# A change to a kernel

A Trainium2 kernel in Tile. Each change is traced through the code before it is run; then its result is given, and at the end why.

## The inputs

From the reference program:

~~~python
D_MODEL = 1024
BATCH = 1
SEQ = 1024
DEPTH = 2
EPS = 1e-6
GRID_W = 64
D_MIX = D_MODEL
HEAD_DIM = 64
ATT_HEADS = (D_MIX // 2) // HEAD_DIM
ATT_KV_HEADS = 2
ATT_GROUP = ATT_HEADS // ATT_KV_HEADS
ATT_WIDTH = ATT_HEADS * HEAD_DIM
KV_WIDTH = ATT_KV_HEADS * HEAD_DIM
ATT_SCALE = HEAD_DIM ** -0.5
Q_BLOCK = 128
ROPE_THETA = 10000.0
ROPE_AXIS_DIM = HEAD_DIM // 2
HGRN_WIDTH = D_MIX // 4
HGRN_DK = 64
HGRN_DV = 64
HGRN_HEADS = HGRN_WIDTH // HGRN_DV
HGRN_CHUNK = 16
CONV_WIDTH = D_MIX - ATT_WIDTH - HGRN_WIDTH
CONV_KERNEL = 31
CONV_PAD = (CONV_KERNEL - 1) // 2
D_FF = 4 * D_MODEL
IN_COLS = ATT_WIDTH + 2 * KV_WIDTH + 5 * HGRN_WIDTH + 2 * CONV_WIDTH
kernel_name = "hybrid_parallel_heads_encoder"
_drawn_inputs = setup_inputs
def setup_inputs(seed: int = 0) -> dict:
    key = jax.random.key(seed)
    ks = jax.random.split(key, 16)
    n = lambda k, shape: jax.random.normal(k, shape, jnp.float32)
    return {
        "x": n(ks[0], (BATCH, SEQ, D_MODEL)),
        "w_in": n(ks[1], (DEPTH, D_MODEL, IN_COLS)) * D_MODEL ** -0.5,
        "w_out": n(ks[2], (DEPTH, D_MIX, D_MODEL)) * D_MIX ** -0.5,
        "norm_mix": 1.0 + 0.05 * n(ks[3], (DEPTH, D_MODEL)),
        "norm_mlp": 1.0 + 0.05 * n(ks[4], (DEPTH, D_MODEL)),
        "q_norm": 1.0 + 0.05 * n(ks[5], (DEPTH, HEAD_DIM)),
        "k_norm": 1.0 + 0.05 * n(ks[6], (DEPTH, HEAD_DIM)),
        "hgrn_lb_fwd": 0.5 * n(ks[7], (DEPTH, HGRN_WIDTH)),
        "hgrn_lb_bwd": 0.5 * n(ks[8], (DEPTH, HGRN_WIDTH)),
        "hgrn_norm": 1.0 + 0.05 * n(ks[9], (DEPTH, HGRN_WIDTH)),
        "conv_w": n(ks[10], (DEPTH, CONV_KERNEL, CONV_WIDTH)) * CONV_KERNEL ** -0.5,
        "conv_b": 0.02 * n(ks[11], (DEPTH, CONV_WIDTH)),
        "conv_ln_g": 1.0 + 0.05 * n(ks[12], (DEPTH, CONV_WIDTH)),
        "conv_ln_b": 0.02 * n(ks[13], (DEPTH, CONV_WIDTH)),
        "w_mlp_in": n(ks[14], (DEPTH, D_MODEL, D_FF)) * D_MODEL ** -0.5,
        "w_mlp_out": n(ks[15], (DEPTH, D_FF, D_MODEL)) * D_FF ** -0.5,
    }
def setup_inputs(seed=0):
    import zlib
    import numpy as np
    out = dict(_drawn_inputs(seed))
    spreads = {}
    factors = {'q_norm': 8.0, 'k_norm': 8.0, 'hgrn_norm': 2.9, 'conv_b': 3.613, 'conv_ln_b': 7.071}
    for name, (base, spread) in spreads.items():
        noise = np.random.default_rng([zlib.crc32(name.encode()), seed]).standard_normal(out[name].shape)
        drawn = base * np.exp(spread * noise) if base else spread * noise
        out[name] = __import__('jax').numpy.asarray(drawn.astype(out[name].dtype))
    for name, factor in factors.items():
        out[name] = (out[name] * factor).astype(out[name].dtype)
    return out
~~~

## The kernel

This version passes the check below. Parts that the changes do not touch are left out, as marked.

~~~python
from contextlib import ExitStack
import numpy as np
import concourse.bass as bass
import concourse.tile as tile
from concourse import mybir
from concourse._compat import with_exitstack
F32 = mybir.dt.float32
F32R = mybir.dt.float32r
I32 = mybir.dt.int32
U8 = mybir.dt.uint8
AF = mybir.ActivationFunctionType
ALU = mybir.AluOpType
AX = mybir.AxisListType
P = 128
L = 1024
DM = 1024
KT = DM // P
DFF = 4096
DEPTH = 2
ZT = 20
EPS = 1e-6
CK = 31
CPAD = 15
LEVELS = (2, 4, 8, 16, 32, 64)
NPAIR = DFF // P // 2
SG = 4
ZORDER = (16, 18, 17, 19, 6, 10, 12, 14, 8, 5, 4, 0, 1, 2, 3, 7, 11, 13, 15, 9)
PAR = {}
_n = 0
for _name, _w in (
    ("nmix", 8), ("nmlp", 8), ("qn", 1), ("kn", 1), ("lbf", 2), ("lbb", 2), ("hn", 2),
    ("cw", 2 * CK), ("cb", 2), ("lg", 2), ("lb", 2),
):
    PAR[_name] = (_n, _w)
    _n += _w
NPAR = _n
@with_exitstack
def tile_hybrid_trunk(
    ctx: ExitStack,
    tc: tile.TileContext,
    xin: bass.AP,
    w_in: bass.AP,
    w_out: bass.AP,
    w1: bass.AP,
    w2: bass.AP,
    par_d: bass.AP,
    const_d: bass.AP,
    rope_d: bass.AP,
    mask_d: bass.AP,
    out: bass.AP,
):
    nc = tc.nc
    cnt = [0]
    def nm(s):
        cnt[0] += 1
        return f"{s}_{cnt[0]}"
    class Pool:
        def __init__(self, name, side="left", space=None):
            self.st = ExitStack()
            kw = {} if space is None else {"space": space}
            if space is None:
                kw["side"] = side
            self.p = self.st.enter_context(tc.tile_pool(name=nm(name), bufs=1, **kw))
        def t(self, shape, tag, bufs=1, dt=F32):
            return self.p.tile(list(shape), dt, tag=tag, name=nm(tag), bufs=bufs)
        def close(self):
            self.st.close()
    dram = Pool("dram", space=bass.MemoryType.DRAM)
    psum = Pool("psum", space=bass.MemoryType.PSUM)
    cst = Pool("cst")
    wp = Pool("wp")
    sp_ = Pool("sp")
    for p in (dram, psum, cst, wp, sp_):
        ctx.callback(p.close)
    mixd = dram.t([4, P, L], "mixd")
    xd = dram.t([KT, P, L], "xd")
    qd = dram.t([4, P, L], "qd")
    kd = dram.t([P, L], "kd")
    gd = dram.t([2, P, L], "gd")
    xmd = dram.t([KT, P, L], "xmd")
    ad = dram.t([DFF // P, P, L], "ad")
    def ps2():
        return psum.t([P, 2, 512], "S2", bufs=2)
    def psc():
        return psum.t([P, 512], "c", bufs=2)
    def pse():
        return psum.t([P, 512], "e", bufs=2)
    def tmp(shape=(P, L), dt=F32):
        return sp_.t(shape, "tmp", bufs=4, dt=dt)
    def x8(shape=(P, L), dt=F32):
        return sp_.t(shape, "x8", bufs=8, dt=dt)
    par = cst.t([P, DEPTH, NPAR], "par")
    cons = cst.t([P, 260], "cons")
    masks = cst.t([P, len(LEVELS), P], "masks", dt=U8)
    ident = cons[:, 0:128]
    hsel = cons[:, 128:130]
    ones = cons[:, 130:131]
    mean_w = cons[:, 131:132]
    same_head = cons[:, 132:260]
    def pv(l, name, i=0, w=1):
        o, n = PAR[name]
        return par[:, l, o + i : o + i + w]
    lbt = cst.t([P, DEPTH, 2, 2], "lbt")
    oml = cst.t([P, DEPTH, 2, 2], "oml")
    e_ = cst.t([P, DEPTH, 2, 2], "lbe")
    m_ = cst.t([P, 2, 2], "lbm")
    def lower_bounds():
        lbv = [
            par[:, l, PAR["lbf"][0] : PAR["lbf"][0] + 4].rearrange("p (a b) -> p a b", a=2) for l in range(DEPTH)
        ]
        nc.vector.tensor_tensor(m_, lbv[0], lbv[1], op=ALU.max)
        for l in range(DEPTH):
            nc.vector.tensor_tensor(e_[:, l], lbv[l], m_, op=ALU.subtract)
        nc.scalar.activation(e_, e_, AF.Exp)
        nc.vector.tensor_tensor(m_, e_[:, 0], e_[:, 1], op=ALU.add)
        nc.vector.reciprocal(m_, m_)
        for l in range(DEPTH):
            nc.vector.tensor_tensor(e_[:, l], e_[:, l], m_, op=ALU.mult)
        nc.vector.tensor_tensor(lbt[:, 0], e_[:, 0], e_[:, 0], op=ALU.subtract)
        nc.vector.tensor_tensor(m_, e_[:, 0], e_[:, 1], op=ALU.add)
        nc.vector.tensor_tensor(lbt[:, 1], m_, e_[:, 0], op=ALU.subtract)
        nc.vector.tensor_scalar(oml, lbt, -1.0, 1.0, op0=ALU.mult, op1=ALU.add)
    def rstd(src, n, scale):
        a = cst.t([P, 16], "nwa", bufs=2)[:, :n]
        y = cst.t([P, 16], "nwy", bufs=3)[:, :n]
        t = cst.t([P, 16], "nwt", bufs=2)[:, :n]
        nc.vector.tensor_scalar(a, src, scale, EPS, op0=ALU.mult, op1=ALU.add)
        nc.vector.tensor_scalar(y.bitcast(I32), a.bitcast(I32), -0.5, 1597463007.0, op0=ALU.mult, op1=ALU.add)
        for _ in range(3):
            nc.vector.scalar_tensor_tensor(t, y, -0.5, y, op0=ALU.mult, op1=ALU.mult)
            nc.vector.tensor_tensor(t, t, a, op=ALU.mult)
            nc.vector.scalar_tensor_tensor(y, t, 1.5, y, op0=ALU.add, op1=ALU.mult)
        return y
    def tok_sums(dst, src, rhs):
        n = rhs.shape[1]
        for tt in range(8):
            nc.tensor.matmul(
                dst[:, tt * n : (tt + 1) * n], src[:, tt * P : (tt + 1) * P], rhs, start=True, stop=True
            )
    def widen(compact, heads):
        w = tmp((P, 8, heads, P // heads))
        nc.scalar.activation(
            w,
            compact.rearrange("p (a b) -> p a b", b=heads).unsqueeze(3).to_broadcast([P, 8, heads, P // heads]),
            AF.Copy,
        )
        return w.rearrange("p a b c -> p a (b c)")
    def flip(w, half):
        b = pse()
        for q in range(4):
            nc.tensor.transpose(b[:, q * P : (q + 1) * P], w[:, half * 4 + q], ident)
        return b
    wsrc, wready = [], []
    for l in range(DEPTH):
        wsrc += [(w_in[l, c], nc.vector) for c in ZORDER]
        wsrc += [(w_out[l, j], nc.gpsimd) for j in range(KT)]
    def wnext(ahead=2):
        wahead(ahead + 1)
        return wready.pop(0)
    def wahead(n):
        while wsrc and len(wready) < n:
            wready.append(wtile(*wsrc.pop(0)))
    def wtile(src, eng):
        raw = wp.t([P, 1024], "raw", bufs=2)
        nc.sync.dma_start(raw, src)
        hi = wp.t([P, 1024], "whi", bufs=3, dt=F32R)
        lo = wp.t([P, 1024], "wlo", bufs=3, dt=F32R)
        nc.scalar.activation(hi, raw, AF.Copy)
        eng.tensor_tensor(lo, raw, hi.bitcast(F32), op=ALU.subtract)
        return hi, lo
    def split(x, hi, lo, g=None, eng=nc.vector):
        if g is None:
            nc.scalar.activation(hi, x, AF.Copy)
            eng.tensor_tensor(lo, x, hi.bitcast(F32), op=ALU.subtract)
        else:
            nc.scalar.activation(hi, x, AF.Copy, scale=g)
            nc.vector.scalar_tensor_tensor(lo, x, g, hi.bitcast(F32), op0=ALU.mult, op1=ALU.subtract)
    def dense(*a):
        drain(dense_steps(*a))
    def dense_steps(zp, whi, wlo, xs, order=range(KT)):
        order = list(order)
        for k in order:
            wh = whi[:, k * P : (k + 1) * P]
# ... lines 184 to 186 left out
            for w, xx, first, last in ((wh, xh, f, False), (wh, xl, False, False), (wl, xh, False, z)):
                for h in range(2):
                    nc.tensor.matmul(
                        zp[h] if type(zp) is list else zp[:, h, :], w, xx[:, h * 512 : (h + 1) * 512], start=first, stop=last
                    )
            yield
    def norm_stats(ssq):
        sp = pse()
        tok_sums(sp, ssq, ones)
        rc = cst.t([P, 8], "Rc", bufs=2)
        nc.vector.tensor_copy(rc, rstd(sp[:, 0:8], 8, 1.0 / DM))
        w = widen(rc, 1)
        rb = sp_.t([P, L], "Rb")
        for h in range(2):
            nc.scalar.activation(rb[:, h * 512 : (h + 1) * 512], flip(w, h), AF.Copy)
        return rc, rb
    class Norm:
        def __init__(self, gain):
            self.xs, self.gain, self.order, self.sums = [None] * KT, gain, [], 0
            self.ssq = tmp()
        def add(self, k, x, sq=True):
            xh = xsp.t([P, L], "xs", bufs=16, dt=F32R)
            xl = xsp.t([P, L], "xs", bufs=16, dt=F32R)
            split(x, xh, xl, self.gain(k))
            self.xs[k] = (xh, xl)
            self.order.append(k)
            if sq:
                self.square(x)
        def square(self, x, eng=nc.gpsimd):
            if self.sums == 0:
                nc.scalar.activation(self.ssq, x, AF.Square)
            else:
                sq = tmp()
                nc.scalar.activation(sq, x, AF.Square)
                eng.tensor_tensor(self.ssq, self.ssq, sq, op=ALU.add)
            self.sums += 1
        def done(self):
            self.rc, self.rb = norm_stats(self.ssq)
            return self.rc, self.rb
    def halves(t):
        return t[:, 0:512], t[:, 512:1024]
    def drain(gen):
        for _ in gen:
            pass
    xsp = Pool("xs")
    norm = Norm(lambda k: pv(0, "nmix", k))
    xk = [x8() for _ in range(KT)]
    for k in range(KT):
        if k < 2:
            wready.append(wtile(*wsrc.pop(0)))
            nc.sync.dma_start(*((par, par_d) if k == 0 else (cons, const_d)))
        nc.sync.dma_start(xk[k], xin[k])
        norm.add(k, xk[k], sq=False)
    for k in range(KT):
        norm.square(xk[k], nc.vector)
    lower_bounds()
    for l in range(DEPTH):
        src_d = xin if l == 0 else xd
        xs = norm.xs
        hg = Pool("hg", side="right")
        zcols = list(ZORDER)
        def norm_now(got=[]):
            if not got:
                got.append(norm.done())
            return got[0]
        def zsteps(col, then):
            assert zcols.pop(0) == col
            whi, wlo = wnext()
            if col == ZORDER[2]:
                zp = [psc(), psc()]
            else:
                zp = ps2()
            yield from dense_steps(zp, whi, wlo, xs, norm.order)
            then(zp if type(zp) is list else zp.rearrange("p a b -> p (a b)"))
            yield
        def ztile(col):
            got = []
            drain(zsteps(col, got.append))
            return got[0]
        def evac(zp, dst):
            rb = norm_now()[1]
            if type(zp) is list:
                for o, z, b in zip(halves(dst), zp, halves(rb)):
                    nc.vector.tensor_tensor(o, z, b, op=ALU.mult)
            else:
                nc.vector.tensor_tensor(dst, zp, rb, op=ALU.mult)
        us = []
        def conv_in(i):
            a, s, got = tmp(), tmp(), []
            yield from zsteps(16 + i, got.append)
            for k, _ in enumerate(zsteps(18 + i, got.append)):
                if k == (4 if l == 0 else 0):
                    norm_now()
                yield
            evac(got[0], a)
            evac(got[1], s)
            nc.scalar.activation(s, s, AF.Sigmoid)
            u = x8()
            nc.gpsimd.tensor_tensor(u, a, s, op=ALU.mult)
            us.append(u)
        def conv(i):
            u = us[i]
            y = x8()
            wof = PAR["cw"][0] + i * CK
            nc.vector.tensor_scalar(
                y, u, par[:, l, wof + CPAD : wof + CPAD + 1], pv(l, "cb", i), op0=ALU.mult, op1=ALU.add
            )
            for tap in range(CK):
# ... lines 295 to 301 left out
                )
                yield
            ys.append(y)
        def conv_all():
            yield from conv(0)
            yield from conv(1)
            yield from conv_tail(ys)
        ys = []
        def conv_tail(ys):
            both = tmp()
            nc.gpsimd.tensor_tensor(both, ys[0], ys[1], op=ALU.add)
            yield
            sp = pse()
            tok_sums(sp, both, mean_w)
# ... lines 316 to 318 left out
            for h in range(2):
                b = flip(w, h)
                for y in ys:
                    sl = y[:, h * 512 : (h + 1) * 512]
                    nc.vector.tensor_tensor(sl, sl, b, op=ALU.subtract)
            sq = []
            for y in ys:
                q = tmp()
                nc.scalar.activation(q, y, AF.Square)
                sq.append(q)
            nc.gpsimd.tensor_tensor(sq[0], sq[0], sq[1], op=ALU.add)
            yield
            sp = pse()
            tok_sums(sp, sq[0], mean_w)
# ... lines 333 to 338 left out
            for i, y in enumerate(ys):
                s = tmp()
                nc.gpsimd.tensor_scalar(y, y, pv(l, "lg", i), pv(l, "lb", i), op0=ALU.mult, op1=ALU.add)
                nc.scalar.activation(s, y, AF.Sigmoid)
                nc.gpsimd.tensor_tensor(s, s, y, op=ALU.mult)
                nc.sync.dma_start(mixd[2 + i], s)
        class Hgrn:
            def __init__(self, ls, mid=lambda: None):
                self.ls = ls
                X = self.X = hg.t([P, 4, L], "X")
                T = self.T = hg.t([P, 2, L], "T")
# ... lines 350 to 415 left out
            def scores(self, lev):
                X = self.X
# ... lines 418 to 448 left out
            def core(self):
# ... lines 450 to 482 left out
                for d in range(2):
                    U = pse()
# ... lines 485 to 536 left out
                for h in range(2):
                    sl = o[:, h * 512 : (h + 1) * 512]
                    nc.vector.tensor_tensor(sl, sl, flip(w, h), op=ALU.mult)
                nc.sync.dma_start(mixd[ls], o)
                yield
        drain(conv_in(0))
        drain(conv_in(1))
        cg = conv_all()
        rc, rb = norm_now()
        if l == 0:
            mraw = x8((P, len(LEVELS), P))
            nc.sync.dma_start(mraw, mask_d)
            nc.vector.tensor_copy(masks, mraw)
        h0 = Hgrn(0)
        ropeC = x8()
        ropeS = x8()
        nc.sync.dma_start(ropeC, rope_d[0])
        nc.sync.dma_start(ropeS, rope_d[1])
        swap = [(i + 16) % 32 for i in range(32)]
        def rope(x):
            sh = tmp()
            nc.vector.stream_shuffle(sh, x, swap)
            nc.gpsimd.tensor_tensor(x, x, ropeC, op=ALU.mult)
            nc.vector.tensor_tensor(sh, sh, ropeS, op=ALU.mult)
            nc.vector.tensor_tensor(x, x, sh, op=ALU.add)
        VS = []
        def vpart(zp):
            v = tmp()
            evac(zp, v)
            yield
            VS[:] = [x8((P, 8, P), dt=F32R) for _ in range(2)]
            for hf in range(2):
                vp = pse()
# ... lines 570 to 573 left out
                for g in range(2):
                    hi = VS[g][:, hf * 4 : hf * 4 + 4, 0:64]
                    nc.scalar.activation(hi, vp[:, :, 64 * g : 64 * g + 64], AF.Copy)
                    nc.vector.tensor_tensor(
                        VS[g][:, hf * 4 : hf * 4 + 4, 64:128], vp[:, :, 64 * g : 64 * g + 64], hi.bitcast(F32),
                        op=ALU.subtract,
                    )
        def kpart(zp):
            kz = tmp()
            evac(zp, kz)
            sq = tmp()
            nc.scalar.activation(sq, kz, AF.Square)
            yield
            sp = pse()
            tok_sums(sp, sq, hsel)
            krw = widen(rstd(sp[:, 0:16], 16, 1.0 / 64), 2)
            nc.gpsimd.tensor_scalar(kz, kz, pv(l, "kn"), 0.0, op0=ALU.mult, op1=ALU.add)
            rope(kz)
            for h in range(2):
                sl = kz[:, h * 512 : (h + 1) * 512]
                nc.vector.tensor_tensor(sl, sl, flip(krw, h), op=ALU.mult)
            nc.sync.dma_start(kd, kz)
        r2 = cst.t([P, 8], "r2")
        nc.vector.tensor_tensor(r2, rc, rc, op=ALU.mult)
        nqc = cst.t([P, 4, 16], "nqc")
        def qpart(zp, j):
            qz = tmp()
            sq = tmp()
            nc.scalar.activation(sq, zp, AF.Square)
            nc.scalar.activation(qz, zp, AF.Copy, scale=pv(l, "qn"))
            yield
            sp = pse()
            tok_sums(sp, sq, hsel)
# ... lines 607 to 615 left out
            rope(qz)
            nc.sync.dma_start(qd[j], qz)
        def qkv():
            rest = []
            def start(part):
                rest.append(part)
                next(part)
            for col, part in [(5, vpart), (4, kpart)] + [(j, lambda zp, j=j: qpart(zp, j)) for j in range(4)]:
                for k, _ in enumerate(zsteps(col, lambda zp: start(part(zp)))):
                    if k == 2 and rest:
                        drain(rest.pop(0))
                    yield
            drain(rest.pop(0))
        qg = qkv()
# ... lines 630 to 632 left out
        drain(qg)
        while not ys[1:]:
            next(cg)
        KH, KL = [], []
        def keys(g):
            kk = tmp()
            nc.sync.dma_start(kk[0:64], kd[64 * g : 64 * g + 64])
            nc.sync.dma_start(kk[64:128], kd[64 * g : 64 * g + 64])
            kh = x8(dt=F32R)
            kl = x8(dt=F32R)
            split(kk, kh, kl)
            KH.append(kh)
            KL.append(kl)
        units = [(h, half, qt) for h in range(8) for half in range(2) for qt in range(4)]
        QSs, Ps, PTs, mrs = {}, {}, {}, {}
        def att_query(hf):
            h, half, _ = units[hf * 4]
            j, hh = h // 2, h % 2
            qq, QS = halves(x8()) if hf == 0 else (tmp((P, 512)), None)
            for r in range(2):
                nc.sync.dma_start(
                    qq[64 * r : 64 * r + 64], qd[j, 64 * hh : 64 * hh + 64, half * 512 : half * 512 + 512]
                )
            QS = ap_.t([P, 512], "QS", bufs=2, dt=F32R) if QS is None else QS.bitcast(F32R)
            nc.scalar.activation(QS, qq, AF.Copy)
            eng = nc.gpsimd if hf > 1 else nc.vector
            eng.tensor_tensor(QS[64:128], qq[64:128], QS[64:128].bitcast(F32), op=ALU.subtract)
            QSs[hf] = QS
        def att_scores(u):
            h, half, qt = units[u]
            j, hh, g = h // 2, h % 2, h // 4
            S = ps2()
            qs = QSs[u // 4][:, qt * P : (qt + 1) * P]
            for kk, first in ((KH[g], True), (KL[g], False)):
                for hb in range(2):
                    nc.tensor.matmul(
                        S[:, hb, :], qs, kk[:, hb * 512 : (hb + 1) * 512], start=first, stop=not first
                    )
            mx = cst.t([P, 4], "mx", bufs=4)
            ci = (half * 4 + qt) * 2 + hh
            if u == 0:
                Pt = x8((P, 2, 512))
            elif u == 1:
                Pt = hg.t([P, 2, 512], "m4", bufs=5)
            else:
# ... lines 678 to 682 left out
            nc.vector.reciprocal(mx[:, 3:4], mx[:, 2:3])
            nc.gpsimd.tensor_scalar(Pt, Pt, mx[:, 3:4], 0.0, op0=ALU.mult, op1=ALU.add)
            Ps[u] = Pt
        att_query(0)
# ... lines 687 to 693 left out
        def att_flip(u, hb):
# ... lines 695 to 703 left out
            lo = pl[:, :, (u % 2) * P : (u % 2 + 1) * P]
            src = t.rearrange("p (a b) -> p a b", a=4)
            nc.scalar.activation(hi, src, AF.Copy)
            nc.vector.tensor_tensor(lo, src, hi.bitcast(F32), op=ALU.subtract)
        PVs = {}
        def att_values(pr, hb):
            h, half, _ = units[pr * 2]
            j, hh, g = h // 2, h % 2, h // 4
            if j not in mrs:
                mrs[j] = x8()
            if pr % 2 == 0 and hb == 0:
                PVs[0] = pse()
            pvp = PVs[0]
            cs = slice((pr % 2) * 256, (pr % 2) * 256 + 256)
            n = 0
            for kb in range(4):
                for pt in PTs[(pr, hb)]:
                    nc.tensor.matmul(
                        pvp[:, cs], VS[g][:, hb * 4 + kb, :], pt[:, kb, :],
                        start=hb == 0 and n == 0, stop=hb == 1 and n == 7,
                    )
                    n += 1
            if pr % 2 == 1 and hb == 1:
                rows = slice(64 * hh, 64 * hh + 64)
                ot = tmp((P, 2, 512))
                nc.scalar.activation(ot[rows, 0], pvp[64:128], AF.Copy)
                nc.scalar.activation(ot[rows, 1], pvp[0:64], AF.Copy)
                nc.gpsimd.tensor_tensor(
                    mrs[j][rows, half * 512 : half * 512 + 512], ot[rows, 0], ot[rows, 1], op=ALU.add
                )
        mixs = [None] * KT
        def mix_split(k, raw, pool, tag, bufs, eng=nc.vector):
            mh = pool.t([P, L], tag, bufs=bufs, dt=F32R)
            ml = pool.t([P, L], tag, bufs=bufs, dt=F32R)
            split(raw, mh, ml, eng=eng)
            mixs[k] = (mh, ml)
        NU = len(units)
        mxp = None
        todo = [6, 7, 4, 5]
        for u in range(NU):
            if u % 4 == 0 and u + 4 < NU:
                att_query(u // 4 + 1)
            if u + 2 < NU:
# ... lines 747 to 750 left out
            att_flip(u, 1)
            if gen is not None and u % 2 == 0:
                try:
                    next(gen)
                except StopIteration:
                    gen = None
                    hg.close()
                    mxp = Pool("mx", side="right")
            if mxp is not None:
                if todo:
                    k = todo.pop(0)
                    mr = tmp()
                    nc.sync.dma_start(mr, mixd[(k - 4) % 4])
                    mix_split(k, mr, mxp, "mx", 12)
                for j in (0, 1):
                    if u >= 16 * j + 18 and mixs[j] is None:
                        mix_split(j, mrs[j], mxp, "mx", 12)
        att_values(NU // 2 - 1, 0)
        att_values(NU // 2 - 1, 1)
        ap_.close()
        xsp = Pool("xs")
        for j in (2, 3):
            mix_split(j, mrs[j], xsp, "xs", 16, nc.vector)
        xT = []
        norm = Norm(lambda k: None)
        for j in range(KT):
            xt = tmp()
            nc.sync.dma_start(xt, src_d[j])
            whi, wlo = wnext(min(2, KT - 1 - j))
            zp = ps2()
            dense(zp, whi, wlo, mixs, (6, 7, 4, 5, 0, 1, 2, 3))
            nc.vector.tensor_tensor(xt, xt, zp.rearrange("p a b -> p (a b)"), op=ALU.add)
            nc.sync.dma_start(xmd[j], xt)
            norm.square(xt, nc.vector if j == KT - 1 else nc.gpsimd)
            xT.append(x8())
            nc.scalar.activation(xT[j], xt, AF.Copy, scale=pv(l, "nmlp", j))
        mxp.close()
        mtp = Pool("mt", side="right")
        xs = norm.xs
        last_l = l == DEPTH - 1
        def m_t():
            return mtp.t([P, L], "m", bufs=14)
        def b_t():
            return xsp.t([P, L], "xs", bufs=16)
        def parts(src, box):
            hi, lo = halves(box.bitcast(F32R))
            a = nc.scalar.activation(hi, src, AF.Copy)
            v = nc.vector.tensor_tensor(lo, src, hi.bitcast(F32), op=ALU.subtract)
            if chain is not None:
                for e, i in zip("av", (a, v)):
                    if e in chain:
                        tc.add_manual_dep(i.ins, chain[e].name, mybir.DependencyInfo(
                            mybir.DependencyClass.NoSync, mybir.DependencyReason.DATA), reason="order")
                    chain[e] = i.ins
            return hi, lo
        chain = {}
        def add(dst, a, b):
            nc.gpsimd.tensor_tensor(dst, a, b, op=ALU.add)
        def sub(dst, a, b):
            nc.gpsimd.tensor_tensor(dst, a, b, op=ALU.subtract)
        PASSES = ((0, 0), (0, 1), (1, 0))
        R4 = range(4)
        def unit(kh, n, kt):
            return xT[4 * kh + kt][:, n * 512 : (n + 1) * 512]
        BC, B = {}, {}
        def x_parts(name):
            if name == "M1":
                B[1] = [unit(0, 0, kt) for kt in R4]
                BC[name] = [parts(B[1][kt], b_t()) for kt in R4]
                B[2] = [unit(0, 1, kt) for kt in R4]
            elif name == "M2":
                B[3] = [unit(1, 0, kt) for kt in R4]
                BC[name] = [parts(B[3][kt], b_t()) for kt in R4]
                B[4] = [unit(1, 1, kt) for kt in R4]
            elif name == "M5":
                BC[name] = []
                for kt in R4:
                    nc.vector.tensor_tensor(B[1][kt], B[2][kt], B[1][kt], op=ALU.subtract)
                    BC[name].append(parts(B[1][kt], b_t()))
            elif name == "M3":
                BC[name] = [parts(B[4][kt], m_t()) for kt in R4]
            elif name == "M6":
                for kt in R4:
                    sub(B[2][kt], B[4][kt], B[2][kt])
                    nc.vector.tensor_tensor(B[4][kt], B[4][kt], B[1][kt], op=ALU.subtract)
                BC[name] = [parts(B[4][kt], m_t()) for kt in R4]
            elif name == "M4":
                for kt in R4:
                    sub(B[3][kt], B[3][kt], B[4][kt])
                BC[name] = [parts(B[3][kt], m_t()) for kt in R4]
            else:
                BC[name] = [parts(B[2][kt], m_t() if kt < 2 else b_t()) for kt in R4]
        wflip = [0]
        def w_box():
            wflip[0] += 1
            return wp.t([P, 1024], "whi" if wflip[0] % 2 else "wlo", bufs=3)
        raws, S, WC = {}, {}, {}
        def load_pair(p):
            raws[p] = []
            for i in range(2):
                t = wp.t([P, 1024], "raw", bufs=2) if p % 2 == 0 else b_t()
                nc.sync.dma_start(t, w1[l, 2 * p + i])
                raws[p].append(t)
        def spare(p):
            return tmp() if p % 2 == 0 else x8()
        def w_parts(p, name):
            (a11, a12), (a21, a22) = halves(raws[p][0]), halves(raws[p][1])
            if name == "M1":
                S[p] = halves(spare(p))
                add(S[p][0], a21, a22)
                src = a11
            elif name == "M2":
                src = a12
            elif name == "M5":
                sub(a11, S[p][0], a11)
                src = S[p][0]
            elif name == "M3":
                sub(a12, a12, a11)
                src = a12
            elif name == "M6":
                sub(a21, a22, a11)
                src = a11
            else:
                src = a22 if name == "M4" else a21
            WC[p, name] = parts(src, w_box())
        st = {}
        def product(p, name):
            d = st.setdefault(p, {})
            if name in ("M1", "M5"):
                d["P" if name == "M1" else "R"] = psc() if name == "M1" else pse()
            elif name == "M2":
                d["Q"], d["S"] = (lambda t: (t[:, 0, :], t[:, 1, :]))(ps2())
            bank = d[{"M1": "P", "M6": "P", "M7": "P", "M2": "Q", "M4": "S", "M5": "R", "M3": "R"}[name]]
            w = WC.pop((p, name))
            n = 0
            for kt in R4:
                for i, j in PASSES:
                    nc.tensor.matmul(
                        bank, w[i][:, kt * P : (kt + 1) * P], BC[name][kt][j],
                        start=n == 0 and name not in ("M6", "M7", "M3"), stop=n == 11,
                        skip_group_check=True,
                    )
                    n += 1
            def join(m, h, a, b):
                o = d["o"][m][:, h * 512 : (h + 1) * 512]
                nc.vector.tensor_tensor(o, a, b, op=ALU.add)
                nc.vector.scalar_tensor_tensor(
                    o, o, 0.0, rb[:, h * 512 : (h + 1) * 512], op0=ALU.max, op1=ALU.mult
                )
                nc.scalar.activation(o, o, AF.Square)
            if name == "M1":
                d["m1"], d["r5"] = halves(spare(p))
                nc.scalar.activation(d["m1"], bank, AF.Copy)
            elif name == "M2":
                d["o"] = [spare(p), spare(p)]
                join(0, 0, bank, d["m1"])
            elif name == "M5":
                nc.scalar.activation(d["r5"], bank, AF.Copy)
            elif name == "M3":
                nc.scalar.activation(d["m1"], bank, AF.Copy)
            elif name == "M6":
                join(0, 1, bank, d["m1"])
                nc.sync.dma_start(ad[2 * p], d["o"][0])
            elif name == "M7":
                nc.scalar.activation(S[p][1], bank, AF.Copy)
                join(1, 1, bank, d["r5"])
                join(1, 0, d["S"], S[p][1])
                nc.sync.dma_start(ad[2 * p + 1], d["o"][1])
        seq = [(p, n) for p in range(NPAIR) for n in ("M1", "M5", "M2", "M3", "M6", "M4", "M7")]
        WT, AT, ST, CB = {}, {}, {}, {}
        NAMES = ("M1", "M2", "M5", "M3", "M6", "M7", "M4")
        def load2(sg, i):
            for q in range(SG):
                f = 2 * (sg * SG + q) + i
                early = i == 0 and q < 2
                t = x8() if early else m_t()
                nc.sync.dma_start(t, w2[l, f])
                a = x8() if early or i == 1 else m_t()
                nc.sync.dma_start(a, ad[f])
                WT[q, i], AT[q, i] = t, a
        AHEAD = 4
        nload, nsplit = 0, 0
        for k, (p, name) in enumerate(seq):
            while nload < NPAIR and nload <= max(1, p + 1):
                load_pair(nload)
                nload += 1
            while nsplit < len(seq) and nsplit <= k + AHEAD:
                if seq[nsplit][1] not in BC:
                    x_parts(seq[nsplit][1])
                w_parts(*seq[nsplit])
                nsplit += 1
            product(p, name)
            if k == 1:
                rc, rb = norm.done()
            if k == 7 - AHEAD:
                chain = None
            if k == len(seq) - 10:
                load2(0, 0)
        if not last_l:
            norm = Norm(lambda k: pv(l + 1, "nmix", k))
        xT = []
        def reload(ks):
            for k in ks:
                xT.append(b_t() if k < 4 else m_t())
                nc.sync.dma_start(xT[k], xmd[k])
        reload(range(6))
        def parts2(sg, name, q):
            if q == 0 and (name == "M2" or name == "M1" and sg > 0):
                load2(sg, 0 if name == "M1" else 1)
                if sg == 0:
                    reload(range(6, KT))
            def tsub(dst, x, y):
                (nc.vector if sg == 0 else nc.gpsimd).tensor_tensor(dst, x, y, op=ALU.subtract)
            w0, a0 = (halves(t[q, 0]) for t in (WT, AT))
            a11, a21 = w0
            b11, b12 = a0
            if name == "M1":
                src = (a11, b11)
            else:
                a12, a22 = halves(WT[q, 1])
                b21, b22 = halves(AT[q, 1])
            if name == "M2":
                s, t = ST[q] = halves(tmp())
                add(s, a21, a22)
                src = (a12, b21)
            elif name == "M5":
                tsub(b11, b12, b11)
                sub(a11, ST[q][0], a11)
                src = (ST[q][0], b11)
            elif name == "M3":
                sub(a12, a12, a11)
                tsub(ST[q][1], b22, b11)
                src = (a12, b22)
            elif name == "M6":
                sub(a21, a22, a11)
                tsub(b12, b22, b12)
                src = (a11, ST[q][1])
            elif name == "M7":
                tsub(b21, b21, ST[q][1])
                src = (a21, b12)
            elif name == "M4":
                src = (a22, b21)
            if q < 3:
                boxes = b_t(), b_t()
            else:
                boxes = wp.t([P, 1024], "whi", bufs=3), wp.t([P, 1024], "wlo", bufs=3)
            CB[sg, name, q] = [parts(x, box) for x, box in zip(src, boxes)]
        stages = [(sg, n) for sg in range(DFF // P // 2 // SG) for n in NAMES]
        bank = {}
        TARGET = {
            "M1": ((0, 0),), "M2": ((0, 0),), "M6": ((0, 1),), "M4": ((1, 0),), "M7": ((1, 0), (1, 1)),
            "M5": ((1, 1),), "M3": ((0, 1),),
        }
        nparts = 0
        for k, (sg, name) in enumerate(stages):
            final = sg == stages[-1][0]
            if name == "M1":
                two = [ps2(), ps2()]
                bank["P"] = [two[dt % 2][:, dt // 2, :] for dt in R4]
            elif name in ("M2", "M4", "M5"):
                bank["Q"] = [psc() if dt % 2 else pse() for dt in R4]
            banks = bank["P" if name in ("M1", "M6", "M7") else "Q"]
            if final and name == "M4":
                wahead(2)
            for dt in R4:
                while nparts < min(4 * len(stages), 4 * k + dt + 6):
                    parts2(*stages[nparts // 4], nparts % 4)
                    nparts += 1
                n = 0
                for q in range(SG):
                    w, a = CB[sg, name, q]
                    for i, j in PASSES:
                        nc.tensor.matmul(
                            banks[dt], w[i][:, dt * P : (dt + 1) * P], a[j],
                            start=n == 0 and name not in ("M6", "M7", "M3"), stop=n == 3 * SG - 1,
                            skip_group_check=True,
                        )
                        n += 1
                for m, h in TARGET[name]:
                    x = xT[4 * m + dt]
                    sl = x[:, h * 512 : (h + 1) * 512]
                    nc.vector.tensor_tensor(sl, sl, banks[dt], op=ALU.add)
                if final and last_l and name == "M7":
                    nc.sync.dma_start(out[4 + dt, :, 512:1024], xT[4 + dt][:, 512:1024])
                if final and name in ("M6", "M4"):
                    j = dt + (4 if name == "M4" else 0)
                    if last_l:
                        cols = slice(0, 1024 if name == "M6" else 512)
                        nc.sync.dma_start(out[j, :, cols], xT[j][:, cols])
                    else:
                        norm.add(j, xT[j])
                        nc.sync.dma_start(xd[j], xT[j])
        mtp.close()
    xsp.close()
def host_layout(inputs):
    f = lambda n: np.asarray(inputs[n])
    c = np.ascontiguousarray
    x = c(f("x").reshape(L, DM).T).reshape(KT, P, L)
    w_in = c(f("w_in").reshape(DEPTH, KT, P, ZT, P).transpose(0, 3, 2, 1, 4)).reshape(DEPTH, ZT, P, DM)
    w_out = c(f("w_out").reshape(DEPTH, KT, P, KT, P).transpose(0, 3, 2, 1, 4)).reshape(DEPTH, KT, P, DM)
    w1 = c(f("w_mlp_in").reshape(DEPTH, KT, P, DFF // P, P).transpose(0, 3, 2, 1, 4)).reshape(DEPTH, DFF // P, P, DM)
    w2 = c(f("w_mlp_out").reshape(DEPTH, DFF // P, P, DM))
    par = np.zeros((P, DEPTH, NPAR), np.float32)
    def put(name, a):
        o, w = PAR[name]
        par[:, :, o : o + w] = a.reshape(P, DEPTH, w)
# ... lines 1057 to 1092 left out
    return {
        "x_t": x, "w_in_t": w_in, "w_out_t": w_out, "w1_t": w1, "w2_t": w2,
        "par_t": par, "cons_t": cons, "rope_t": rope, "masks_t": masks,
    }
def kernel(**inputs):
    import concourse.bacc as _bacc
    from concourse.bass_utils import run_bass_kernel_spmd as _run
    nc = _bacc.Bacc("TRN2", target_bir_lowering=False, num_devices=1)
    arrays = host_layout(inputs)
    args = [
        nc.dram_tensor(n, a.shape, mybir.dt.from_np(a.dtype), kind="ExternalInput").ap()
        for n, a in arrays.items()
    ]
    o = nc.dram_tensor("out_t", (KT, P, L), F32, kind="ExternalOutput").ap()
# ... lines 1107 to 1112 left out
~~~

## The check

Each version is built for the chip and then run in the instruction-level simulator with its race detector on. The run must end, and the outputs must be finite and agree with the reference within bounds. A version can fail by a data race, a semaphore race, a deadlock, NaN or inf, wrong values, a read of memory that it has not written, or a refusal by the build. The simulator fills memory that was never written with NaN and refuses most reads of bytes that still belong to an earlier tile. Tile gives a tile its slot at its first write; tiles of one tag take their slots in the order in which the code first writes them, while other ready work may be reordered; a deadlock over slots is found when the kernel is built.

## Change 1, to the kernel above

~~~diff
--- before.py
+++ after.py
@@ -24,6 +24,7 @@
 LEVELS = (2, 4, 8, 16, 32, 64)
 NPAIR = DFF // P // 2
 SG = 4
+NAMES = ("M1", "M2", "M5", "M3", "M6", "M7", "M4")
 ZORDER = (16, 18, 17, 19, 6, 10, 12, 14, 8, 5, 4, 0, 1, 2, 3, 7, 11, 13, 15, 9)
 PAR = {}
 _n = 0
@@ -78,7 +79,7 @@
     kd = dram.t([P, L], "kd")
     gd = dram.t([2, P, L], "gd")
     xmd = dram.t([KT, P, L], "xmd")
-    ad = dram.t([DFF // P, P, L], "ad")
+    ad = dram.t([DFF // P // 2, 7, P, 512], "ad")
     def ps2():
         return psum.t([P, 2, 512], "S2", bufs=2)
     def psc():
@@ -809,6 +810,20 @@
         def sub(dst, a, b):
             nc.gpsimd.tensor_tensor(dst, a, b, op=ALU.subtract)
         PASSES = ((0, 0), (0, 1), (1, 0))
+        def store_halves(p, names, t):
+            for n, h in zip(names, halves(t)):
+                nc.sync.dma_start(ad[p, NAMES.index(n)], h)
+        def side(p, o, c, d):
+            (b11, b12), (b21, b22) = halves(o[0]), halves(o[1])
+            (t1, t2), (t3, t4) = halves(c), halves(d)
+            nc.sync.dma_start(ad[p, NAMES.index("M1")], b11)
+            store_halves(p, ("M2", "M3"), o[1])
+            nc.gpsimd.tensor_tensor(t1, b12, b11, op=ALU.subtract)
+            nc.gpsimd.tensor_tensor(t2, b22, t1, op=ALU.subtract)
+            store_halves(p, ("M5", "M6"), c)
+            nc.gpsimd.tensor_tensor(t4, b21, t2, op=ALU.subtract)
+            nc.gpsimd.tensor_tensor(t3, b22, b12, op=ALU.subtract)
+            store_halves(p, ("M7", "M4"), d)
         R4 = range(4)
         def unit(kh, n, kt):
             return xT[4 * kh + kt][:, n * 512 : (n + 1) * 512]
@@ -910,24 +925,27 @@
                 nc.scalar.activation(d["m1"], bank, AF.Copy)
             elif name == "M6":
                 join(0, 1, bank, d["m1"])
-                nc.sync.dma_start(ad[2 * p], d["o"][0])
             elif name == "M7":
                 nc.scalar.activation(S[p][1], bank, AF.Copy)
                 join(1, 1, bank, d["r5"])
                 join(1, 0, d["S"], S[p][1])
-                nc.sync.dma_start(ad[2 * p + 1], d["o"][1])
+                side(p, d["o"], *((b_t(), b_t()) if p == NPAIR - 1 else (x8(), x8())))
         seq = [(p, n) for p in range(NPAIR) for n in ("M1", "M5", "M2", "M3", "M6", "M4", "M7")]
-        WT, AT, ST, CB = {}, {}, {}, {}
-        NAMES = ("M1", "M2", "M5", "M3", "M6", "M7", "M4")
+        WT, AS, ST, CB = {}, {}, {}, {}
         def load2(sg, i):
             for q in range(SG):
-                f = 2 * (sg * SG + q) + i
-                early = i == 0 and q < 2
-                t = x8() if early else m_t()
-                nc.sync.dma_start(t, w2[l, f])
-                a = x8() if early or i == 1 else m_t()
-                nc.sync.dma_start(a, ad[f])
-                WT[q, i], AT[q, i] = t, a
+                t = m_t() if i == 1 else b_t() if sg == 0 else x8()
+                nc.sync.dma_start(t, w2[l, 2 * (sg * SG + q) + i])
+                WT[q, i] = t
+        def load_a(sg, name):
+            for h in range(2):
+                t = b_t() if sg == 0 and name == "M1" else m_t()
+                q = sg * SG + 2 * h
+                nc.sync.dma_start(
+                    t.rearrange("p (q t) -> p q t", q=2),
+                    ad[q : q + 2, NAMES.index(name)].rearrange("q p t -> p q t"),
+                )
+                yield from halves(t)
         AHEAD = 4
         nload, nsplit = 0, 0
         for k, (p, name) in enumerate(seq):
@@ -946,55 +964,50 @@
                 chain = None
             if k == len(seq) - 10:
                 load2(0, 0)
+                AS[0, "M1"] = list(load_a(0, "M1"))
         if not last_l:
             norm = Norm(lambda k: pv(l + 1, "nmix", k))
         xT = []
         def reload(ks):
             for k in ks:
-                xT.append(b_t() if k < 4 else m_t())
+                xT.append(x8() if k < 4 else m_t())
                 nc.sync.dma_start(xT[k], xmd[k])
-        reload(range(6))
+        reload(range(KT))
         def parts2(sg, name, q):
             if q == 0 and (name == "M2" or name == "M1" and sg > 0):
                 load2(sg, 0 if name == "M1" else 1)
-                if sg == 0:
-                    reload(range(6, KT))
-            def tsub(dst, x, y):
-                (nc.vector if sg == 0 else nc.gpsimd).tensor_tensor(dst, x, y, op=ALU.subtract)
-            w0, a0 = (halves(t[q, 0]) for t in (WT, AT))
-            a11, a21 = w0
-            b11, b12 = a0
+            if q == 0:
+                for n in (name, NAMES[(NAMES.index(name) + 1) % 7]):
+                    g = sg + (n == "M1" and name == "M4")
+                    if (g, n) not in AS and g < DFF // P // 2 // SG:
+                        AS[g, n] = list(load_a(g, n))
+            a11, a21 = halves(WT[q, 0])
+            if name != "M1":
+                a12, a22 = halves(WT[q, 1])
             if name == "M1":
-                src = (a11, b11)
-            else:
-                a12, a22 = halves(WT[q, 1])
-                b21, b22 = halves(AT[q, 1])
-            if name == "M2":
-                s, t = ST[q] = halves(tmp())
-                add(s, a21, a22)
-                src = (a12, b21)
+                src = a11
+            elif name == "M2":
+                ST[q] = tmp((P, 512))
+                add(ST[q], a21, a22)
+                src = a12
             elif name == "M5":
-                tsub(b11, b12, b11)
-                sub(a11, ST[q][0], a11)
-                src = (ST[q][0], b11)
+                sub(a11, ST[q], a11)
+                src = ST[q]
             elif name == "M3":
                 sub(a12, a12, a11)
-                tsub(ST[q][1], b22, b11)
-                src = (a12, b22)
+                src = a12
             elif name == "M6":
                 sub(a21, a22, a11)
-                tsub(b12, b22, b12)
-                src = (a11, ST[q][1])
+                src = a11
             elif name == "M7":
-                tsub(b21, b21, ST[q][1])
-                src = (a21, b12)
-            elif name == "M4":
-                src = (a22, b21)
+                src = a21
+            else:
+                src = a22
             if q < 3:
                 boxes = b_t(), b_t()
             else:
                 boxes = wp.t([P, 1024], "whi", bufs=3), wp.t([P, 1024], "wlo", bufs=3)
-            CB[sg, name, q] = [parts(x, box) for x, box in zip(src, boxes)]
+            CB[sg, name, q] = [parts(x, box) for x, box in zip((src, AS[sg, name][q]), boxes)]
         stages = [(sg, n) for sg in range(DFF // P // 2 // SG) for n in NAMES]
         bank = {}
         TARGET = {
~~~

### Trace

1. Hunks in order.
 - `NAMES` moves to module level.
 - `ad` becomes `[16, 7, P, 512]`, one half-tile per pair and product name.
 - `store_halves` and `side` are new: two extra tiles per pair, three GpSimd subtractions plus one more for `t3`, and seven stores.
 - `product` drops both `ad` stores and calls `side` at M7, with tag `x8`, or tag `xs` for pair 15.
 - `load2` loads weights only: `m` for i=1, `xs` for sg 0, else `x8`. `load_a` loads two pairs per tile.
 - `reload` puts xT[0..3] in `x8`, xT[4..7] in `m`, all before the stage loop.
 - `parts2` loses its activation subtractions; `ST[q]` becomes `[P, 512]`.

2. Does each name hold the right operand? The old code used, in order: M1 b11; M2 b21; M5 t1=b12-b11; M3 b22, with t2=b22-t1; M6 t2; M7 b22-b12; M4 b21-t2. In `side`, `ad[p, M1]` gets b11, and `("M2", "M3")` zipped with `halves(o[1])` gives b21 and b22. `("M5", "M6")` with c gives t1 and t2. `("M7", "M4")` with d gives t3=b22-b12 and t4=b21-t2. All seven match, and all seven slots are written before any read.

3. Is `o` complete when `side` runs? o[0] gets half 0 at M2 and half 1 at M6. o[1] gets half 1, then half 0, by the two joins just before the call. Tile orders GpSimd after VectorE and ScalarE through the tile accesses. `tensor_tensor` on GpSimd has only SBUF operands here, which the engine can reach.

4. Index check of `load_a`. For sg=0, h=0 gives q=0 and reads `ad[0:2, n]`; h=1 reads `ad[2:4, n]`. For sg=3 these are 12:14 and 14:16, the last valid pairs. `"q p t -> p q t"` matches the destination `[P, 2, 512]`, with partitions in dim 0. `yield from halves(t)` lists pairs 4sg+0..3, so `AS[sg, name][q]` is pair sg*SG+q. The weights use `2 * (sg * SG + q) + i`, the same pair.

5. Is every `AS` key made before use? At (0,M1), q=0, M1 was loaded at k=102 and M2 is loaded now. A middle trip, (1,M3), finds M3 and loads M6. At M4 the next name is M1 with g=sg+1. At (3,M4), g=4 fails `g < DFF // P // 2 // SG`. No key is missing.

6. Is the DRAM order held? The k=102 read takes pairs 0..3, stored at k=6..27. Pairs 12..15 are read in sg 3. Ad is a tile from a pool, so Tile tracks its read-after-write, and the layer-1 stores against layer-0 reads. The Trainium skill's DMA page says the completion semaphore is the ordering a dependent DMA needs; Tile emits that wait.

7. `x8`, 8 slots, first trips. xT fills all eight. Their last reads are the x_parts of pair 0, finished by split index 6 at k=2. S[1] is first written at split index 7 (k=3), then c and d of pair 0 at k=6. None of the xT reads needs a later `x8` tile, so the slots come free. For odd p the order is S[p], c/d of p-1, m, o0, o1, c/d of p: about seven live including S[p+2] or its neighbours. Earlier ones are released by joins, stores and `side`'s subtractions; the later `x8` tiles that these write are o1, c and d of the same pair, and S, m, o0, o1, c and d are six of eight.

8. `xs`, 16 slots, around k=102. Held: M1, M2, M5 parts (12), two of M7, and two raw tiles of pair 15, so 16. Can the six new loads at (14,M6) block themselves? They need frees from product (15,M1) at k=105, four slots, and (15,M5) at k=106, four more. If later stores queued behind these loads on sync, pair 14's c and d would stay in `x8`; with S, m, o0, o1 of pair 15 that is six of eight. All raw weights were requested by k=98. Products 105 and 106 therefore proceed, and the loads follow. Pair 15's c and d take two further freed slots at k=111. No cycle.

9. `xs` in the stages. sg 0 holds four weight tiles, two M1 activations and c/d until their stores; M1 boxes take six, M2 q0 two, making 16. M2 q1 waits for c/d or the M1 tiles; the stores need only GpSimd, and the M1 tiles need only parts q0..3, whose boxes come earlier. In the final stages norm.add holds eight after M6; M7 boxes six, M4 boxes reuse M7's after its matmuls. The last eight are written after all boxes were requested. It closes, since xT no longer takes four slots here.

10. `m`, 14 slots. MLP1 holds 14, released from k=108 on. Then xT[4..7] 4, WT[.,1] 4, the current name 2, the next 2: twelve. The turn (sg,M4) to (sg+1,M1) adds two from an older name, 14 at most, and older tiles are released by their own parts. WT[.,1] of the next group is requested at M2, after the M4 parts were emitted.

11. `x8` in the stages: xT[0..3] 4 plus four weights in sg 1 is eight. sg 2 needs sg 1's weights, last read at M7 (`src = a21`), emitted before `load2(2, 0)`. At the start, S, m, o0, o1 of pair 15 and c/d of 14 are six; two reloads go in at once and two follow the stores. `load2(1, 0)` follows pair 15's release.

12. Weight algebra: ST=a21+a22, a11'=ST-a11, a12'=a12-a11', a21'=a22-a11'; sources per name equal the old ones. `tmp`: four `ST` per group, freed at M5; the norm sum is first written in the final M6. PSUM banks and start flags are untouched. The tags keep their sizes, so SBUF does not grow; `ad` grows only in HBM, to about 29 MB.

13. Lines left out (att_*, conv, core, among others) are not touched by the diff. The riskiest new access is the k=102 `xs` loads into a full tag; it closes by the M1 and M5 products of pair 15, which need none of those slots. The seven-way name mapping closes in step 2. The forecast is that the check is passed.

Verdict before the run: it passes the check (chance of passing: 86 in 100).

### Result

The version passed the check. It also gave the right result on a Trainium2 chip.

## Why change 1 passed

A near version deadlocked:

~~~text
DeadlockException: Deadlock detected!
Tile raw_1725_10672 (needed by I-10673, InstDMACopy from kernel.py::166) is waiting for a slot of tag 'raw' of pool 'wp_4' (bufs=2); all of that tag's slots are held by raw_1704_10570, raw_1707_10576.
Tile xs_1324_8167 (needed by I-8170, InstActivation from kernel.py::798) is waiting for a slot of tag 'xs' of pool 'xs_919' (bufs=16); all of that tag's slots are held by xs_1285_7939, xs_1286_7941, xs_1287_7943, xs_1288_7945, xs_1290_7949, xs_1307_8132, xs_1308_8134, xs_1309_8136, xs_1310_8138, xs_1311_8140, xs_1312_8142, xs_1313_8144, xs_1314_8146, xs_1321_8160, xs_1322_8161, xs_1323_8166.
[cut]
~~~

From that version to this one:

~~~diff
--- before.py
+++ after.py
@@ -930,10 +930,10 @@
                 join(1, 1, bank, d["r5"])
                 join(1, 0, d["S"], S[p][1])
-                side(p, d["o"], x8(), x8())
+                side(p, d["o"], *((b_t(), b_t()) if p == NPAIR - 1 else (x8(), x8())))
         seq = [(p, n) for p in range(NPAIR) for n in ("M1", "M5", "M2", "M3", "M6", "M4", "M7")]
         WT, AS, ST, CB = {}, {}, {}, {}
         def load2(sg, i):
             for q in range(SG):
-                t = b_t() if sg == 0 and i == 0 else m_t()
+                t = m_t() if i == 1 else b_t() if sg == 0 else x8()
                 nc.sync.dma_start(t, w2[l, 2 * (sg * SG + q) + i])
                 WT[q, i] = t
@@ -971,5 +971,5 @@
         def reload(ks):
             for k in ks:
-                xT.append(b_t())
+                xT.append(x8() if k < 4 else m_t())
                 nc.sync.dma_start(xT[k], xmd[k])
         reload(range(KT))
@@ -1004,7 +1004,5 @@
             else:
                 src = a22
-            if q == 0:
-                boxes = x8(), x8()
-            elif q < 3:
+            if q < 3:
                 boxes = b_t(), b_t()
             else:
~~~

The riskiest tag is `xs`: 16 slots, shared by the group-0 weights, the M1 activations and the `b_t()` boxes. Boxes are freed only by the stage's matmuls, which need the parts of all four q.

The near version's `reload` used `xT.append(b_t())`. Its message names 16 holders. By creation order they are likely four `load2` weights (xs_1285 to xs_1288), one M1 activation (xs_1290), eight `xT` tiles (xs_1307 to xs_1314) and three boxes (xs_1321 to xs_1323): 4 + 1 + 8 + 3 = 16.

The activation at kernel.py::798 needs xs_1324. The `xT` tiles live until the end of the layer, the weights until M7, and xs_1290 until q=3's parts, so nothing can be released. The `raw` wait is likely behind the same stall.

Now `xT.append(x8() if k < 4 else m_t())` takes no `xs` slot. `boxes = b_t(), b_t()` for `q < 3` costs six, so M1 completes with four weights, two activations, pair 15's two side tiles and six boxes: 14 of 16. Moving q=0's boxes to `xs` leaves the `x8` tag's eight slots for four `xT` tiles and four weights. The rule, from the message and the stated slot rule: a full tag whose releases all wait on a later tile of that tag is a deadlock.

The trace in hindsight. The forecast was right. Step 9 decided it: it counted M1's boxes, weights, activations and side tiles to 16 with M2's first two boxes, and saw that M1's own boxes come earlier. Steps 10 and 11 recount to 14 and 8. Only a detail of step 6 is false: the M1 halves of pairs 12..15 are loaded by the parts of (2,M4), not in sg 3; those loads still come after all the stores, so the order holds. Step 9 does not list M6's six boxes overlapping `norm.add` in the last group; M6's last product frees them, and that product needs no further `xs` tile. The pass and the chip's right result settle the doubts over slots, name mapping and DRAM order. No step rested on left-out lines.

To carry over. When tiles move between tags, count at the first stage every long-lived tile of the tag plus all boxes that must exist before that stage's products can free any of them.
